# A change to a kernel

A Trainium2 kernel in raw Bass. Each change is traced through the code before it is run; then its result is given, and at the end why.

## The inputs

From the reference program:

~~~python
D_MODEL = 1024
BATCH = 1
SEQ = 1024
DEPTH = 1
DEC_BATCH = 8
DEC_SEQ = 4
PAST_LEN = 1024
PAGE_SIZE = 128
A_HEAD_DIM = 64
A_WIDTH = D_MODEL // 2
A_HEADS = A_WIDTH // A_HEAD_DIM
A_GROUPS = 2
A_HPG = A_HEADS // A_GROUPS
A_STATE = 64
A_CONV = 4
A_CONV_DIM = A_WIDTH + 2 * A_GROUPS * A_STATE
A_CHUNK = 128
B_CH = 16
B_WIDTH = D_MODEL // 2
B_GROUPS = B_WIDTH // B_CH
B_STATE = 64
C_HEAD_DIM = 64
C_WIDTH = D_MODEL // 2
C_HEADS = C_WIDTH // C_HEAD_DIM
C_KV_HEADS = 2
C_GQA = C_HEADS // C_KV_HEADS
C_KV_WIDTH = C_KV_HEADS * C_HEAD_DIM
WINDOW = 128
REL_BUCKETS = 32
REL_MAX_DIST = 128
D_FF = -(-8 * D_MODEL // (3 * 256)) * 256
N_BRANCH = 3
EPS = 1e-6
OFF_Z = 0
OFF_XBC = OFF_Z + A_WIDTH
OFF_DT = OFF_XBC + A_CONV_DIM
OFF_U = OFF_DT + A_HEADS
OFF_Q = OFF_U + B_WIDTH
OFF_K = OFF_Q + C_WIDTH
OFF_V = OFF_K + C_KV_WIDTH
OFF_GATE = OFF_V + C_KV_WIDTH
IN_COLS = OFF_GATE + N_BRANCH * D_MODEL
kernel_name = 'hybrid_ssd_s5_swa_step'
~~~

The reference program's inputs, by name, type and shape:

~~~text
x_prompt: float32 [1, 1024, 1024]
x_sample: float32 [8, 4, 1024]
state_ssd: float32 [1, 8, 8, 64, 64]
state_conv: float32 [1, 8, 3, 768]
state_s5_re: float32 [1, 8, 32, 64]
state_s5_im: float32 [1, 8, 32, 64]
cache_k: float32 [1, 8, 128, 2, 64]
cache_v: float32 [1, 8, 128, 2, 64]
norm1_w: float32 [1, 1024]
w_in: float32 [1, 1024, 5640]
conv_w: float32 [1, 4, 768]
conv_b: float32 [1, 768]
ssd_a_log: float32 [1, 8]
ssd_dt_bias: float32 [1, 8]
ssd_d: float32 [1, 8]
ssd_norm_w: float32 [1, 512]
s5_lam_re: float32 [1, 32, 64]
s5_lam_im: float32 [1, 32, 64]
s5_log_dt: float32 [1, 32]
s5_b_re: float32 [1, 32, 64, 16]
s5_b_im: float32 [1, 32, 64, 16]
s5_c_re: float32 [1, 32, 16, 64]
s5_c_im: float32 [1, 32, 16, 64]
s5_d: float32 [1, 32, 16]
s5_w_glu: float32 [1, 512, 1024]
attn_sinks: float32 [1, 8]
w_br_a: float32 [1, 512, 1024]
w_br_b: float32 [1, 512, 1024]
w_br_c: float32 [1, 512, 1024]
w_out: float32 [1, 1024, 1024]
norm2_w: float32 [1, 1024]
w_ffn_up: float32 [1, 1024, 5632]
w_ffn_down: float32 [1, 2816, 1024]
rel_bias: float32 [32, 8]
final_norm_w: float32 [1024]
~~~

## The kernel

This version passes the check below. Parts that the changes do not touch are left out, as marked.

~~~python
from contextlib import ExitStack
import math
import numpy as np
import concourse.bass as bass
from concourse import mybir
F32 = mybir.dt.float32
F32R = mybir.dt.float32r
BF16 = mybir.dt.bfloat16
ACT = mybir.ActivationFunctionType
ALU = mybir.AluOpType
AX = mybir.AxisListType
P = 128
D = 1024
SEQ = 1024
NSEQ, DSEQ = 8, 4
SMP = NSEQ * DSEQ
T = SEQ + SMP
KD = D // P
NBLK = SEQ // P
SUB = 8
CH = SEQ // SUB
CB = P // SUB
HD = 64
# ... lines 24 to 29 left out
FFN_PASSES = [6, 6, 5, 5]
# ... lines 31 to 34 left out
UNIT0, TILE0, TILE_END = {}, {}, []
_u = _m = 0
for _name, _n, _per in STAGES:
    UNIT0[_name], TILE0[_name] = _u, _m
    for _ in range(_n):
        _m += _per
        _u += 1
        TILE_END.append(_m)
# ... lines 43 to 48 stand in the diff
BHALF = 264
BW = 2 * BHALF
def buckets(dist):
    n = np.maximum(dist, 0)
    exact = NBUCKET // 2
    nf = np.maximum(n, 1).astype(np.float32)
    large = exact + (np.log(nf / np.float32(exact)) / np.float32(math.log(128 / exact))
# ... lines 56 to 92 left out
def build(nc, io):
    NG = 32
    NP = NG // 2
    UC = CH + 1 + 2 * NSEQ
    YC = CH + 1 + NSEQ
    top = ExitStack()
    ps_all = top.enter_context(nc.psum_tensor("ps", [P, 8, 512], F32))
    acc = [ps_all[:, n, :] for n in range(3)]
    bank = [ps_all[:, n, :] for n in range(8)]
    def sb(stack, name, shape, dt=F32):
        return stack.enter_context(nc.sbuf_tensor(name, shape, dt))
    def sem(name):
        return top.enter_context(nc.semaphore(name))
    HH = sb(top, "HH", [P, KD, T], F32R)
    HL = sb(top, "HL", [P, KD, T], F32R)
    WRAW = sb(top, "WRAW", [P, 2, 1024])
    WH = sb(top, "WH", [P, 2, 1024], F32R)
    WL = sb(top, "WL", [P, 2, 1024], F32R)
    GT = sb(top, "GT", [P, T])
# ... lines 112 to 147 left out
    U = sb(p1, "U", [P, NG, UC])
# ... lines 149 to 169 left out
    PX = sb(p2, "PX", [P, 12, T])
# ... lines 171 to 183 left out
    XS = sb(pd, "XS", [P, 512])
    CD = sb(pd, "CD", [P, 4, P])
    HS = sb(pd, "HS", [P, 2, 4, HD])
# ... lines 187 to 191 left out
    H0 = sb(pd, "H0", [P, NSEQ, 4, HD])
# ... lines 193 to 196 left out
    BIAS = sb(pt, "BIAS", [P, 8, 2 * P])
    BIASS = sb(pt, "BIASS", [P, 2, P + DSEQ])
    SB = sb(pt, "SB", [P, 2, 4, 2 * P])
    PT = sb(pt, "PT", [P, 2, 512])
    KS = sb(pt, "KS", [P, NSEQ, P + DSEQ])
# ... lines 202 to 204 left out
    GTB = PX[:, 8:10, :]
    MT = PX[:, 10, 0:2 * 384].rearrange("p (a c) -> p a c", a=2)
    VC = PX[:, 11, 0:NSEQ * P].rearrange("p (s d) -> p s d", s=NSEQ)
    VN = GT[0:DSEQ, 0:NSEQ * P]
# ... lines 209 to 227 left out
    def dma_sem(name):
        return sem("dma_" + name)
    et_half, vn_half = sem("exp_acum_half"), sem("v_new_half")
    conv_last, yn_ok = sem("conv_last_tap"), sem("y_a_normed")
    den_ok, den_inv, up_ok, rows_ok = sem("s5_den"), sem("s5_den_inverse"), sem("s5_powers"), sem("s5_rows_ready")
    pool_chain = sem("pool_chain")
    bsscr = nc.dram_tensor("bias_s_scratch", (8, BW_S), F32, kind="Internal").ap()
# ... lines 235 to 281 left out
    pq_done, pq_used, pn_sum = sem("x_square_done"), sem("x_square_added"), sem("x_sum_done")
    pn_root, pn_rc, pn_rs = sem("x_root_done"), sem("x_rstd"), sem("x_rstd_spread")
    s_hot = dma_sem("bucket_selection")
    s_raw = [dma_sem(f"weights{i}") for i in range(2)]
    s_high = [dma_sem(f"weights_high{i}") for i in range(2)]
    first_high = sem("first_weights_high")
    consts_ok, split_ok = sem("consts_ok"), sem("weights_split")
    acc_done = [sem(f"acc_done{n}") for n in range(3)]
    acc_free = [sem(f"acc_free{n}") for n in range(3)]
    sq_done, sq_used = sem("square_done"), sem("square_added")
    ns_done, rs_sq, yl_pool = sem("norm_sum_done"), sem("root_done"), sem("y_low_by_pool")
# ... lines 293 to 295 left out
    s_ust, s_uld, s_bc = dma_sem("u_stored"), dma_sem("u_loaded"), dma_sem("s5_params")
    u_zero, step_ok, ar_ok, mag_ok = sem("u_zeroed"), sem("s5_step"), sem("s5_ar"), sem("s5_mag")
# ... lines 298 to 303 left out
    y_mm, gelu_ok, s_gyst = sem("s5_y_done"), sem("gelu_done"), dma_sem("gelu_stored")
    fin_ok = sem("s5_final")
# ... lines 306 to 312 stand in the diff
    nac_mm, nac_ok = sem("cumsum_done"), sem("cumsum_evicted")
    tr_mm, bt_ok, xs_ok = sem("ssd_transposed"), sem("b_rows_ready"), sem("xs_ready")
# ... lines 315 to 317 left out
    yd_mm, ss_mm, ye_ok = sem("ssd_y_done"), sem("ssd_state_sum"), sem("ssd_y_evicted")
    s_h0, btm_ok = dma_sem("ssd_state_in"), sem("b_by_sequence")
    zt_ok, ya_ok = sem("z_tanh"), sem("y_a_ready")
    s_biass = dma_sem("bias_s_loaded")
    s_bias = [dma_sem(f"bias_loaded{i}") for i in range(2)]
# ... lines 323 to 326 left out
    s_ks, ks_ok, s_vc, vn_mm, vn_ok = (dma_sem("k_cache"), sem("k_all_ready"), dma_sem("v_cache"),
                                       sem("v_new_transposed"), sem("v_new_ready"))
    yh_hi, yh_lo = sem("y_high"), sem("y_low")
    s_gt = [dma_sem(f"gate_loaded{i}") for i in range(2)]
# ... lines 331 to 339 left out
    uscr = nc.dram_tensor("u_scratch", (512, T), F32, kind="Internal").ap()
    gscr = nc.dram_tensor("gelu_scratch", (512, T), F32, kind="Internal").ap()
    bscr = nc.dram_tensor("bias_scratch", (8, 2, BW_P // 2), F32, kind="Internal").ap()
    tscr = nc.dram_tensor("gate_scratch", (24, P, T), F32, kind="Internal").ap()
# ... lines 344 to 357 left out
        dict(src=lambda k: X0[:, k, :], hf=HF, weight="norm1"),
        None,
        dict(tiles=6, width=D, src=lambda k: X1[:, k, :], source_ready=x1_wait("out"), sq=[SQ5, GT], acc=AC5, hf=HF5,
             weight="norm2", stage="out"),
        dict(tiles=6, width=D, src=lambda k: X1[:, k, :], source_ready=x1_wait("down3"), sq=[SQ5, GT], acc=AC5, hf=None,
             weight="normf", stage="down3"),
# ... lines 364 to 394 left out
        for rows, c0, c1 in ((P, 0, NBLK), (SMP, NBLK, NBLK + 1)):
# ... lines 396 to 400 left out
        for rows, c0, c1 in ((P, 0, NBLK), (SMP, NBLK, NBLK + 1)):
# ... lines 402 to 469 left out
        for rows, a, b in parts:
# ... lines 471 to 476 left out
        for rows, a, b in parts:
# ... lines 478 to 529 left out
        for rows, a, b in parts:
# ... lines 531 to 553 left out
        for rows, a, b in parts:
# ... lines 555 to 629 left out
    def _(sp):
        def first_weights(u):
            if u >= 2:
                sp.wait_ge(split_ok, u - 1)
            sp.dma_start(WRAW[:, u % 2, :], io["w"][u]).then_inc(s_raw[u % 2], 16)
        def x_chunk(n, ks=range(KD)):
            c0, w = CHUNKS[n]
            for k in ks:
                sp.dma_start(X0[:, k, c0:c0 + w], io["x"][k][:, c0:c0 + w]).then_inc(x_loaded(n, k), 16)
# ... lines 639 to 646 left out
        sp.dma_start(BC[:], io["bc"]).then_inc(s_bc, 16)
        sp.dma_start(S0[:], io["s0"]).then_inc(s_bc, 16)
        for u in (4, 5, 6):
            first_weights(u)
        sp.wait_ge(s_ust, 64)
        sp.wait_ge(u_zero, 1)
        for st in range(SUB):
# ... lines 654 to 664 stand in the diff
            for st in range(SUB):
                sp.dma_start(bass.AP(tensor=gscr.tensor, offset=st * CH + 16 * T * g0, ap=[[T, 16], [16 * T, ng], [1, CH]]),
                             U[st * 16:(st + 1) * 16, g0:g0 + ng, 0:CH]).then_inc(s_gyst, 16)
            for t in range(DSEQ):
                sp.dma_start(bass.AP(tensor=gscr.tensor, offset=SEQ + t * NSEQ + 16 * T * g0,
                                     ap=[[T, 16], [16 * T, ng], [1, NSEQ]]),
                             U[t * 16:(t + 1) * 16, g0:g0 + ng, CH + 1:YC]).then_inc(s_gyst, 16)
        def gelu_load(j):
            sp.dma_start(GF[:, j, :], gscr[j * P:(j + 1) * P, :]).then_inc(s_gf, 16)
# ... lines 674 to 681 left out
        sp.wait_ge(st_mm, 4)
        sp.wait_ge(sb_mm, 1)
        sp.wait_ge(s_gyst, 36 * 16)
# ... lines 685 to 687 left out
        gelu_stores(3)
        first_weights(17)
# ... lines 690 to 700 stand in the diff
                sp.dma_start(io["y"][k][:, c0:c0 + w], X1[:, k, c0:c0 + w]).then_inc(s_out, 16)
        sp.wait_ge(s_out, 16 * N_OUT_TOTAL)
    @block.gpsimd
# ... lines 704 to 717 stand in the diff
            raw, wh = columns(WRAW[:, u % 2, :]), columns(WH[:, u % 2, :])
            pool.wait_ge(acc_done[2], TILE_END[u - 2])
            nc.gpsimd.dma_start(wh[:, :, 0:8], columns(io["w"][u])[:, :, 0:8]).then_inc(s_high[u % 2], 16)
            pool.wait_ge(s_raw[u % 2], 16 * (u // 2 + 1))
            pool.wait_ge(s_high[u % 2], 16 * (u // 2 - 3))
            nc.gpsimd.tensor_tensor(wh[:, :, 8:16], raw[:, :, 0:8], wh[:, :, 0:8].bitcast(F32),
                                    ALU.subtract).then_inc(split_ok, 1)
# ... lines 725 to 746 left out
        def unit(re, im):
            do(tt(t4[0], re, re))
            do(tt(t4[1], im, im))
            sync()
            do(tt(t4[0], t4[0], t4[1], ALU.add))
            sync()
            do(ts(t4[0], t4[0], -0.5, ALU.mult, 1.5, ALU.add))
            sync()
            do(tt(re, re, t4[0]))
            do(tt(im, im, t4[0]))
            sync()
# ... lines 758 to 870 left out
        def split_apart(u):
# ... lines 872 to 874 left out
            if u >= FIRST:
                nc.gpsimd.dma_start(wh, io["w"][u]).then_inc(s_high[u % 2], 16)
            if u >= FIRST:
                pool.wait_ge(s_high[u % 2], 16 * (u // 2 - 3))
            else:
                pool.wait_ge(first_high, u + 1)
            pool.wait_ge(s_raw[u % 2], 16 * (u // 2 + 1))
            nc.gpsimd.tensor_tensor(wl, WRAW[:, u % 2, :], wh.bitcast(F32), ALU.subtract).then_inc(split_ok, 1)
        def y_low_pool(n):
            if n is None:
                for j in range(4):
                    pool.wait_ge(yh_hi, 12 + j + 1)
                    nc.gpsimd.tensor_tensor(HL[:, j, :], PX[:, j, :], HH[:, j, :].bitcast(F32), ALU.subtract).then_inc(yl_pool, 1)
                return
            c0, w = CHUNKS[n]
            for j in range(4):
# ... lines 891 to 897 stand in the diff
            need = [None if v < 2 else TILE_END[v - 2] for v in range(UNITS)]
            apart = (*range(6), UNIT0["up0"], UNIT0["up0"] + 1)
            for v in apart[6:]:
                need[v + 2] = need[v]
            need[4:6] = 1, 2
            if u in apart:
# ... lines 904 to 908 left out
                if u == 5:
                    pool.wait_ge(acc_done[2], 4)
                    nc.gpsimd.memset(U[:, :, CH:UC], 0.0).then_inc(u_zero, 1)
# ... lines 912 to 918 left out
            if u == 6:
# ... lines 920 to 929 left out
                nc.gpsimd.tensor_copy(MASKSB[:], prm("mask_s")[0:SMP, :]).then_inc(consts_ok, 1)
                u = 9
                continue
# ... lines 933 to 939 stand in the diff
                    y_low_pool(n)
            while e > u + 1 and any(u < v < e for v in Y_LOW):
                e -= 1
            pairs = (e - u) // 2
            if pairs >= 2:
# ... lines 945 to 954 stand in the diff
        def mm3(out, k, slot, rh, rl, start, stop, apart=None):
            if apart is None:
                wh, wl = WH[:, slot, k * P:(k + 1) * P], WL[:, slot, k * P:(k + 1) * P]
            else:
                wh, wl = (a[:, k * P:(k + 1) * P] for a in high_low(apart))
# ... lines 960 to 963 left out
        def fence(inst):
            fence_set(inst)
            fence_wait()
        def fence_set(inst):
            inst.then_inc(row_tile, 1)
            fences[0] += 1
        def fence_wait():
            pe.wait_ge(row_tile, fences[0])
        def tile(no, slot, koff, nk, RH, RL, kbase=0, before=None, chunks=range(3), before_no=None):
# ... lines 973 to 982 left out
        def unit(u, slot, tiles):
            pe.wait_ge(split_ok, u + 1)
            for args, kw in tiles:
                tile(args[0], slot, *args[1:], **kw)
        def gate(g, chunks=range(3)):
            u = (UNIT0["gates1"] + g) if g < 12 else (UNIT0["gates2"] + g - 12)
            no = (TILE0["gates1"] + g) if g < 12 else (TILE0["gates2"] + g - 12)
            unit(u, u % 2, [((no, 0, KD, HH, HL), dict(chunks=chunks))])
# ... lines 991 to 995 left out
        def first_unit(name, before, pairs=4, nk=KD, RH=HH, RL=HL):
# ... lines 997 to 1080 left out
        def stt_rows(q):
            if q == 0:
                for n in range(3):
                    pe.wait_ge(acc_free[n], TILE0["gates1"] + 1)
# ... lines 1085 to 1088 left out
                for j in range(4):
                    last = nc.tensor.transpose(bank[5 + i % 2][:, j * P:(j + 1) * P], wt[:, 4 * (i % 4) + j, :], IDENT)
                last.then_inc(stt_mm, 1)
# ... lines 1092 to 1097 stand in the diff
                    last = nc.tensor.matmul(bank[7][:, c:c + 2 * NSEQ], STT[:, part, pr, :],
                                            U[:, 2 * pr:2 * pr + 2, YC:YC + NSEQ], start=True, stop=True)
            if q == 3:
                last.then_inc(sb_mm, 1)
# ... lines 1102 to 1108 stand in the diff
                pr = 4 * b + j
                for e in range(2):
                    for part in range(2):
                        last = nc.tensor.matmul(bank[3 + part][64 * e:64 * e + 64, j * CH:(j + 1) * CH],
                                                STT[:, part, pr, 64 * e:64 * e + 64], U[:, 2 * pr + e, 0:CH],
# ... lines 1114 to 1193 left out
        def dt_rows():
            for n in range(3):
                pe.wait_ge(acc_free[n], TILE0["proj"] + 7)
# ... lines 1197 to 1199 left out
            nc.tensor.matmul(bank[3][0:SMP, 64:72], DTF[0:16, SEQ:T], fold, start=True, stop=True).then_inc(dt_tr, 1)
        def dt_tile():
            u, no = DT_UNIT, TILE0["proj"] + 6
            pe.wait_ge(split_ok, u + 1)
            for n, (c0, w) in enumerate(CHUNKS):
# ... lines 1205 to 1210 left out
                last.then_inc(acc_done[n], 1)
        simple_loop("proj", 3, KD, HH, HL)
        dt_tile()
        u = DT_UNIT + 1
        unit(u, u % 2, [((TILE0["proj"] + 7, 0, KD, HH, HL), {})])
# ... lines 1216 to 1230 stand in the diff
        def ssd_chunk(n):
            smp = n == NBLK
            rows = SMP if smp else P
            cols = (lambda a: a[:, SEQ:T]) if smp else (lambda a: blk(a, n))
            tri = prm("negtri_s")[0:SMP, :] if smp else prm("negtri")
# ... lines 1236 to 1245 left out
            for i in range(4):
                nc.tensor.transpose(bank[3][0:rows, i * P:(i + 1) * P], cols(PX[:, i, :]), IDENT)
            nc.tensor.transpose(bank[4][0:rows, 0:P], cols(PX[:, 4, :]), IDENT).then_inc(tr_mm, 1)
            fence_wait()
            cb(1).then_inc(cb_mm, 1)
# ... lines 1251 to 1262 stand in the diff
                last = nc.tensor.matmul(bank[5 + g][0:rows, 0:4 * rows], IDB[0:rows, 0:rows],
# ... lines 1264 to 1270 stand in the diff
                for g in range(2):
                    last = nc.tensor.matmul(bank[3][64 * g:64 * g + 64, 0:256], BT[:, 64 * g:64 * g + 64],
                                            XD[:, 256 * g:256 * g + 256], start=True, stop=True)
# ... lines 1274 to 1302 stand in the diff
            for b in bs:
                if b % 4 == 0:
                    pe.wait_ge(btm_ok, b // 4 + 1)
                if b >= 2:
                    pe.wait_ge(h_ok, NBLK + b)
                else:
                    pe.wait_ge(xd_ok, NBLK + 1)
                for g in range(2):
                    last = nc.tensor.matmul(bank[(3, 6)[b % 2]][64 * g:64 * g + 64, 0:256],
                                            BTM[:, b % 4, 64 * g:64 * g + 64],
                                            XD[0:SMP, 256 * g:256 * g + 256], start=True, stop=True)
                last.then_inc(ss_mm, 1)
# ... lines 1315 to 1369 left out
        def branch(t, chunks):
# ... lines 1371 to 1446 left out
        for p, nf in enumerate(FFN_PASSES):
# ... lines 1448 to 1461 left out
    def _(act):
# ... lines 1463 to 1466 left out
        def outs_landed():
            act.wait_ge(s_out, 16 * outs[0])
# ... lines 1469 to 1475 left out
        def gate(g, chunks=range(3)):
            no = (TILE0["gates1"] + g) if g < 12 else (TILE0["gates2"] + g - 12)
            if g >= 1 and 0 in chunks:
                act.wait_ge(s_gst, 16 * g)
            for n in chunks:
                c0, w = CHUNKS[n]
                act.wait_ge(acc_done[n], no + 1)
                nc.scalar.activation(GT[:, c0:c0 + w], acc_of(no, n)[:, 0:w], ACT.Tanh, scale=0.5).then_inc(acc_free[n], 1)
            if 2 in chunks:
                evicted(no)
                act.dma_start(tscr[g], GT[:]).then_inc(s_gst, 16)
# ... lines 1487 to 1504 left out
        def bias_spread(rnd, piece):
# ... lines 1506 to 1510 left out
            for q in (2 * piece, 2 * piece + 1):
                cq = CB // 2 * rnd + q
                for half in range(2):
# ... lines 1514 to 1516 left out
                    for dl0, n in ((0, SUB), (SUB, SUB - 1)):
                        src = BT8[r:r + 8, at + dl0:at + dl0 + SUB * CB].rearrange("h (c d) -> h d c", d=SUB)[:, 0:n, :]
# ... lines 1519 to 1530 left out
            if rnd == 0:
                act.dma_start(bsscr, BTAB[0:8, BROUND:BROUND + BW_S]).then_inc(s_bst, 16)
        def evict_u(j, n):
            c0, w = CHUNKS[n]
            nb = min(w // P, NBLK - c0 // P)
            act.wait_ge(acc_done[n], j + 1)
            last = nc.scalar.copy(as_steps(UF[:, j, :], c0 // P, nb), as_blocks(u_bank(j, n), nb))
# ... lines 1538 to 1550 stand in the diff
        bias_rows(1)
        x_root_act(0)
# ... lines 1553 to 1613 left out
        def gelu_high(js, loaded):
            act.wait_ge(s_gf, 16 * loaded)
            for j in js:
# ... lines 1617 to 1623 stand in the diff
        high_weights(7)
        stt_rows(0)
# ... lines 1626 to 1631 stand in the diff
        taps_in_steps([3, 1, 6])
        gate(3, [2])
# ... lines 1634 to 1665 left out
        for i in range(4):
            no = TILE0["glu"] + 2 * i
            for n, (c0, w) in enumerate(CHUNKS):
                act.wait_ge(acc_done[n], no + 1)
                nc.scalar.activation(GLT[:, n, 0:w], acc[n][:, 0:w], ACT.Sigmoid).then_inc(acc_free[n], 1)
        evicted(TILE0["proj"] - 1)
        act.dma_start(SCV[:], io["scv"]).then_inc(s_scv, 16)
# ... lines 1673 to 1675 left out
        for i, dst in enumerate(dests):
# ... lines 1677 to 1684 left out
            if 8 <= i < 14:
                c = i - 8
                act.wait_ge(conv_ok, c + 1)
                if c >= 2:
                    act.wait_ge(xbc_ok, c - 1)
                nc.scalar.activation(TH[:, c % 2, :], CV[:, c % 2, :], ACT.Tanh).then_inc(th_ok, 1)
        act.wait_ge(cst_ok, 1)
        out_dma(io["conv_p"], CST[:])
        out_dma(io["conv_s"], CSS[:])
        evicted(TILE0["proj"] + 8)
# ... lines 1695 to 1706 stand in the diff
            act.wait_ge(e_mm, 2 * n + 2)
            if n >= 1:
# ... lines 1709 to 1715 left out
            act.sem_inc(et_ok, 1)
# ... lines 1717 to 1727 left out
            if smp:
                out_dma(io["ssd_p"], HS[:, 0, :, :])
            z = PX[:, 8:12, SEQ:T] if smp else PX[:, 8:12, P * n:P * n + P]
            for half in range(2):
# ... lines 1732 to 1747 stand in the diff
        gate(22, [0, 1])
        act.wait_ge(h_ok, NBLK + 1 + NSEQ)
        out_dma(io["ssd_s"], H0[:])
        gate(22, [2])
        def exps(p):
            act.wait_ge(sm_ok, p + 1)
            w = P + DSEQ if ATTN_STEPS[p] is None else 2 * P
            for i in range(4):
# ... lines 1756 to 1765 stand in the diff
                act.wait_ge(acc_done[2], TILE0["branch"] + 8)
            act.wait_ge(yc_ok, (6, 13, NSTEP)[n])
            for j in range(4):
                nc.scalar.copy(HH[:, 4 + j, c0:c0 + w], PU[:, 4 + j, c0:c0 + w]).then_inc(yh_hi, 1)
        def y_high_chunk(n):
            c0, w = CHUNKS[n]
            for j in range(4):
                nc.scalar.copy(HH[:, 4 + j, c0:c0 + w], PU[:, j, c0:c0 + w]).then_inc(yh_hi, 1)
        def load_gate(t):
            q, j = divmod(t, 8)
            if t >= 2:
                act.wait_ge(acc_free[2], TILE0["branch"] + t - 1)
            act.dma_start(GTB[:, t % 2, :], tscr[(8, 0, 16)[q] + j]).then_inc(s_gt[t % 2], 16)
        def pt_rows(p):
# ... lines 1780 to 1786 left out
            nc.scalar.copy(PT[0:k, 1, :], bank[6][0:k, :]).then_inc(pt_ok, 1)
# ... lines 1788 to 1800 left out
        outs_landed()
        act.wait_ge(vt_mm, 1)
        for i in range(2):
            nc.scalar.copy(PX[:, 7, 512 * i:512 * i + 512], bank[6 + i][:]).then_inc(vt_ok, 1)
        y_high_chunk(0)
        exps(0)
# ... lines 1807 to 1836 stand in the diff
                y_high_late(p - 13)
            if p >= 1:
                yc_rows(p)
            if ATTN_STEPS[p] is None:
                out_dma(io["kns"], KS[:, :, DSEQ:P + DSEQ])
                out_dma(io["vns"][P - DSEQ:P], VN.rearrange("p (s d) -> p s d", s=NSEQ))
# ... lines 1843 to 1847 left out
        def x_again(k):
            act.dma_start(X1[:, k, :], io["x"][k]).then_inc(s_x[k], 16)
        for t in range(17, 24):
# ... lines 1851 to 1853 left out
            if t < 21:
                k = t - 17
                act.wait_ge(acc_done[2], TILE0["branch"] + 16)
                act.wait_ge(mix_ok, 24 + 3 * (k + 1))
                nc.scalar.mul(HH[:, k, :], y_dst(k), 0.5).then_inc(mx_hi, 1)
        for n, (c0, w) in enumerate(CHUNKS):
            act.wait_ge(acc_done[n], TILE0["out"])
# ... lines 1861 to 1877 left out
        for p, nf in enumerate(FFN_PASSES):
# ... lines 1879 to 1903 left out
    def _(dve):
# ... lines 1905 to 2046 left out
        for i in range(6):
# ... lines 2048 to 2075 left out
            dve.sem_inc(conv_ok, 1)
            if i == 5:
                dve.sem_inc(cst_ok, 1)
# ... lines 2079 to 2081 left out
                conv_finish(dve, stt, i - 1)
        conv_finish(dve, stt, 5)
        dve.wait_ge(xbc_ok, 6)
# ... lines 2085 to 2093 stand in the diff
            else:
                dve.wait_ge(bt_ok, NBLK + 1)
            tt(BTM, bc(BT[0:SMP, :].unsqueeze(1), [SMP, 4, P]),
               bc(prm("seqmask", 4 * half, 4)[0:SMP, :].unsqueeze(2), [SMP, 4, P])).then_inc(btm_ok, 1)
# ... lines 2098 to 2105 left out
        for n in range(NBLK + 1):
            smp = n == NBLK
# ... lines 2108 to 2113 left out
            tt(XS[0:rows].rearrange("p (h d) -> p h d", d=HD), bank[3][0:rows].rearrange("p (h d) -> p h d", d=HD),
               bc(DTT[0:rows, 5, n, :].unsqueeze(2), [rows, 8, HD])).then_inc(xs_ok, 1)
# ... lines 2116 to 2133 left out
            tt(XD[0:rows].rearrange("p (h d) -> p h d", d=HD), XS[0:rows].rearrange("p (h d) -> p h d", d=HD),
               bc(DE[0:rows, :].unsqueeze(2), [rows, 8, HD])).then_inc(xd_ok, 1)
# ... lines 2136 to 2144 left out
            dve.sem_inc(mm_ok, 1)
            if not smp:
                hp, hn = HS[:, n % 2, :, :], HS[:, (n + 1) % 2, :, :]
                do(tt(hn, hp, bc(ET[:, :, P - 1:P], [P, 4, HD])))
                sync()
                dve.wait_ge(ss_mm, n + 1)
                tt(hn, hn, bank[3][:, 0:256].rearrange("p (k d) -> p k d", d=HD), ALU.add).then_inc(h_ok, 1)
            if smp:
                states_by_sequence(0)
# ... lines 2154 to 2160 stand in the diff
                y_square_sum_dve(n - 1)
            dve.wait_ge(zt_ok, n + 1)
            c0, c1 = (SEQ, T) if smp else (P * n, P * n + P)
            for half in range(2):
                zb = ZB[half][:, :, 0:rows]
                do(stt(zb, zb, 1.0, PX[:, 8 + 2 * half:10 + 2 * half, c0:c1], ALU.add, ALU.mult))
            sync()
            dve.wait_ge(ye_ok, n + 1)
            for half in range(2):
                y = PX[:, 2 * half:2 * half + 2, c0:c1]
# ... lines 2171 to 2176 stand in the diff
        states_by_sequence(1)
        new_states([4, 5])
        y_norm_dve(0)
# ... lines 2180 to 2182 left out
        dve.wait_ge(s_bias[1], 8 * 16)
        def maxima(p):
            a = ATTN_STEPS[p]
            smp, first = a is None, a is not None and a < 2
# ... lines 2187 to 2193 left out
            if p == 2:
                dve.wait_ge(s_bias[0], 8 * 16)
            dve.wait_ge(at_s, p + 1)
            half = 0 if smp else a % 2
            for j in range(2):
                heads = slice(4 * j + 2 * half, 4 * j + 2 * half + 2)
# ... lines 2200 to 2233 left out
        def y_low_chunk(n, late=False):
            c0, w = CHUNKS[n]
            for j in range(4):
                dve.wait_ge(yh_hi, (24 if late else 4 * n) + j + 1)
                tt(HL[:, 4 + j, c0:c0 + w], PU[:, (4 if late else 0) + j, c0:c0 + w], HH[:, 4 + j, c0:c0 + w].bitcast(F32),
                   ALU.subtract).then_inc(yh_lo, 1)
        mt = [0]
        def mix(t):
# ... lines 2242 to 2244 left out
            for n, (c0, w) in enumerate(CHUNKS):
                dve.wait_ge(acc_done[n], no + 1)
                dst = y_dst(j)[:, c0:c0 + w]
                if q == 0:
                    stt(dst, GTB[:, t % 2, c0:c0 + w], 1.0, acc[n][:, 0:w], ALU.add, ALU.mult).then_inc(acc_free[n], 1)
# ... lines 2250 to 2253 left out
                stt(twice, GTB[:, t % 2, c0:c0 + w], 1.0, acc[n][:, 0:w], ALU.add, ALU.mult).then_inc(acc_free[n], 1)
# ... lines 2255 to 2257 left out
        def sample_keys():
            dve.wait_ge(s_biass, 8 * 16)
            dve.wait_ge(s_ks, 16)
            nc.vector.tensor_copy(KS[:, :, P:P + DSEQ],
                                  PX[:, 6, SEQ:T].rearrange("p (t b) -> p b t", b=NSEQ)).then_inc(ks_ok, 1)
            for d in range(2):
                for i in range(4):
                    last = nc.vector.tensor_copy(QS[:, :, 16 * d + 4 * i:16 * d + 4 * i + 4],
                                                 PU[:, 4 + i, SEQ:T].rearrange("p (t b) -> p b t", b=NSEQ))
            last.then_inc(ks_ok, 1)
        maxima(0)
        y_low_chunk(0)
# ... lines 2270 to 2279 stand in the diff
                maxima(p + 1)
            if branch_at(p) == 4:
# ... lines 2282 to 2285 left out
        y_low_chunk(2, late=True)
# ... lines 2287 to 2326 left out
        for p, nf in enumerate(FFN_PASSES):
# ... lines 2328 to 2360 left out
def kernel(**inputs):
# ... lines 2362 to 2385 left out
    branch = []
# ... lines 2387 to 2390 left out
    down = tiles(a["w_ffn_down"][0], 0, KD)
# ... lines 2392 to 2442 left out
    h0 = a["state_ssd"][0].reshape(NSEQ, 2, 4, 64, 64).transpose(1, 4, 0, 2, 3).reshape(P, NSEQ, 4, 64)
    scv = a["state_conv"][0].reshape(NSEQ, 3, 6, P).transpose(3, 2, 1, 0)
    ks = a["cache_k"][0].reshape(NSEQ, P, P).transpose(2, 0, 1)
    vc = a["cache_v"][0].reshape(NSEQ, P, P).transpose(1, 0, 2)
# ... lines 2447 to 2452 left out
    io, arrays = {}, {}
    for name, v in ins.items():
        arrays["in_" + name] = _np.ascontiguousarray(v, dtype=f32)
        io[name] = nc.dram_tensor("in_" + name, v.shape, F32, kind="ExternalInput").ap()
    for name, shape in outs.items():
        io[name] = nc.dram_tensor("out_" + name, shape, F32, kind="ExternalOutput").ap()
# ... lines 2459 to 2477 left out
~~~

## The check

Each version is built for the chip and then run in the instruction-level simulator with its race detector on. The run must end, and the outputs must be finite and agree with the reference within bounds. A version can fail by a data race, a semaphore race, a deadlock, NaN or inf, wrong values, a read of memory that it has not written, or a refusal by the build. The simulator fills memory that was never written with NaN and refuses most reads of bytes that still belong to an earlier tile.

## Change 1, to the kernel above

~~~diff
--- before.py
+++ after.py
@@ -43,6 +43,11 @@
 UNITS = _u
 FIRST = 8
 DT_UNIT = UNIT0["proj"] + 6
+def used_columns(u):
+    for p, nf in enumerate(FFN_PASSES):
+        if UNIT0[f"down{p}"] <= u < UNIT0[f"down{p}"] + 8:
+            return nf * P
+    return 1024
 BW_P = CB * (2 * SUB - 1) * 2 * CB
 BW_S = DSEQ * (P + DSEQ)
 BROUND = BW_P // 4
@@ -306,7 +311,7 @@
     s_out = dma_sem("outputs")
     s_gst = dma_sem("gate_stored")
     s_gf, gg_hi, gg_lo = dma_sem("gelu_loaded"), sem("glu_high"), sem("glu_low")
-    s_scv, cw_ok, cst_ok, conv_ok, th_ok, xbc_ok = (dma_sem("conv_state"), sem("conv_weights"), sem("conv_tails"),
+    s_scv, us_ok, cst_ok, conv_ok, th_ok, xbc_ok = (dma_sem("conv_state"), sem("u_sample_copied"), sem("conv_tails"),
                                                     sem("conv_done"), sem("conv_tanh"), sem("xbc_ready"))
     dt_tr, dt_m, dt_e, ap_ok, ea_ok = (sem("dt_transposed"), sem("dt_minus_abs"), sem("dt_exp"), sem("dtA_ready"),
                                        sem("exp_a_log"))
@@ -654,11 +659,28 @@
             sp.dma_start(U[st * 16:(st + 1) * 16, :, 0:CH],
                          bass.AP(tensor=uscr.tensor, offset=st * CH, ap=[[T, 16], [16 * T, NG], [1, CH]])).then_inc(s_uld, 16)
         first_weights(7)
+        for t in range(DSEQ):
+            sp.dma_start(U[t * 16:(t + 1) * 16, :, CH + 1:YC],
+                         bass.AP(tensor=uscr.tensor, offset=SEQ + t * NSEQ, ap=[[T, 16], [16 * T, NG], [1, NSEQ]])
+                         ).then_inc(s_uld, 16)
         sp.wait_ge(tap_ev, 1)
         sp.dma_start(TAPS[1][0:P - 16], TAPS[0][16:P]).then_inc(s_kt, 16)
-        def weights(i, u, slot):
+        def weights(u, slot, wd):
             sp.wait_ge(split_ok, u - 1)
-            sp.dma_start(WRAW[:, slot, :], io["w"][bass.ds(u, 1)].rearrange("a p n -> (a p) n")).then_inc(s_raw[slot], 16)
+            src = io["w"][u] if isinstance(u, int) else io["w"][bass.ds(u, 1)].rearrange("a p n -> (a p) n")
+            sp.dma_start(WRAW[:, slot, 0:wd], src[:, 0:wd]).then_inc(s_raw[slot], 16)
+        def weights_of(a, b):
+            while a < b:
+                wd, e = used_columns(a), a + 1
+                while e < b and used_columns(e) == wd:
+                    e += 1
+                if e - a >= 2:
+                    with sp.Fori(0, (e - a) // 2) as i:
+                        for s in range(2):
+                            weights(i * 2 + (a + s), (a + s) % 2, wd)
+                if (e - a) % 2:
+                    weights(e - 1, (e - 1) % 2, wd)
+                a = e
         def gelu_stores(b):
             sp.wait_ge(gelu_ok, 2 * (b + 1))
             g0, ng = b * NG // 4, NG // 4
@@ -690,11 +712,30 @@
         sp.wait_ge(s_gf, 48)
         sp.wait_ge(s_gyst, 48 * 16)
         gelu_load(3)
-        with sp.Fori(9, UNITS // 2) as i:
-            for slot in range(2):
-                weights(i, i * 2 + slot, slot)
-        sp.wait_ge(split_ok, UNITS - 2)
-        sp.dma_start(WRAW[:, 0, :], io["w"][UNITS - 1]).then_inc(s_raw[0], 16)
+        weights_of(18, UNIT0["branch"] + 1)
+        def load_bias(half):
+            for s in range(SUB):
+                sp.dma_start(BIAS[s * CB:(s + 1) * CB, :, half * P:half * P + P],
+                             bass.AP(tensor=bscr.tensor, offset=half * (BW_P // 2) + (SUB - 1 - s) * CB,
+                                     ap=[[(2 * SUB - 1) * CB, CB], [BW_P, 8], [1, P]])).then_inc(s_bias[half], 16)
+        sp.wait_ge(pq_done, 3 * KD + NBLK + 1)
+        sp.wait_ge(s_out, 16 * 7)
+        load_bias(1)
+        load_bias(0)
+        weights_of(UNIT0["branch"] + 1, UNIT0["branch"] + 2)
+        sp.wait_ge(btm_ok, 2)
+        for r in range(0, P, 16):
+            sp.dma_start(BIASS[r:r + 16, :, :],
+                         bass.AP(tensor=bsscr.tensor, offset=0,
+                                 ap=[[P + DSEQ, 16], [4 * BW_S, 2], [1, P + DSEQ]])).then_inc(s_biass, 16)
+        sp.wait_ge(ns_done, 1)
+        sp.wait_ge(s_gst, 16 * 10)
+        for t in range(2):
+            sp.dma_start(GTB[:, t, :], tscr[8 + t]).then_inc(s_gt[t], 16)
+        sp.wait_ge(s_out, 16 * 8)
+        sp.dma_start(KS[:, :, 0:P], io["ks"]).then_inc(s_ks, 16)
+        sp.dma_start(VC[:], io["vc"]).then_inc(s_vc, 16)
+        weights_of(UNIT0["branch"] + 2, UNITS)
         for n, (c0, w) in enumerate(CHUNKS):
             for k in range(0, KD, 2):
                 sp.wait_ge(y_ok, KD * n + k + 1)
@@ -704,14 +745,14 @@
     def _(pool):
         nc.gpsimd.memset(ZERO[:], 0.0).then_inc(consts_ok, 1)
         pool.wait_ge(consts_ok, 1)
-        def split(u, slot, loaded, tiles_done):
+        def split(u, slot, loaded, tiles_done, wd):
             if tiles_done is not None:
                 pool.wait_ge(acc_done[2], tiles_done)
             src = io["w"][u] if isinstance(u, int) else io["w"][bass.ds(u, 1)].rearrange("a p n -> (a p) n")
-            nc.gpsimd.dma_start(WH[:, slot, :], src).then_inc(s_high[slot], 16)
+            nc.gpsimd.dma_start(WH[:, slot, 0:wd], src[:, 0:wd]).then_inc(s_high[slot], 16)
             pool.wait_ge(s_raw[slot], loaded)
             pool.wait_ge(s_high[slot], loaded - 64)
-            nc.gpsimd.tensor_tensor(WL[:, slot, :], WRAW[:, slot, :], WH[:, slot, :].bitcast(F32),
+            nc.gpsimd.tensor_tensor(WL[:, slot, 0:wd], WRAW[:, slot, 0:wd], WH[:, slot, 0:wd].bitcast(F32),
                                     ALU.subtract).then_inc(split_ok, 1)
         def split_packed(u):
             columns = lambda w: w.rearrange("p (k c) -> p k c", c=P)
@@ -891,7 +932,7 @@
                 pool.wait_ge(yh_hi, 16 + 4 * n + j + 1)
                 nc.gpsimd.tensor_tensor(HL[:, 4 + j, c0:c0 + w], PU[:, 4 + j, c0:c0 + w],
                                         HH[:, 4 + j, c0:c0 + w].bitcast(F32), ALU.subtract).then_inc(yl_pool, 1)
-        Y_LOW = {UNIT0["branch"] + 2: (None,), UNIT0["branch"] + 9: (0, 1)}
+        Y_LOW = {UNIT0["branch"] + 3: (None,), UNIT0["branch"] + 9: (0, 1)}
         s5_angles()
         u = 0
         while u < UNITS:
@@ -933,7 +974,8 @@
             e = u + 1
             if u >= 8 and u + 1 < UNITS:
                 d = need[u + 1] - need[u]
-                while e < UNITS and e not in apart and e != DT_UNIT and need[e] - need[e - 1] == d:
+                while e < UNITS and e not in apart and e != DT_UNIT and need[e] - need[e - 1] == d and \
+                        used_columns(e) == used_columns(u):
                     e += 1
             if u in Y_LOW:
                 for n in Y_LOW[u]:
@@ -945,10 +987,10 @@
                 with pool.Fori(0, pairs) as i:
                     for s in range(2):
                         v = u + s
-                        split(i * 2 + v, v % 2, i * 16 + 16 * (v // 2 + 1), i * (2 * d) + need[v])
+                        split(i * 2 + v, v % 2, i * 16 + 16 * (v // 2 + 1), i * (2 * d) + need[v], used_columns(u))
                 u += 2 * pairs
             else:
-                split(u, u % 2, 16 * (u // 2 + 1), need[u])
+                split(u, u % 2, 16 * (u // 2 + 1), need[u], used_columns(u))
                 u += 1
     @block.tensor
     def _(pe):
@@ -1092,6 +1134,7 @@
         def sample_sums(q):
             if q == 0:
                 pe.wait_ge(tap_ev, 1)
+                pe.wait_ge(us_ok, 1)
             for pr in range(4 * q, 4 * q + 4):
                 for part in range(2):
                     c = (part * NP + pr) * 2 * NSEQ
@@ -1102,7 +1145,7 @@
         def step_sums(b, half):
             if half == 0 and b == 0:
                 pe.wait_ge(stt_ev, 8)
-                pe.wait_ge(s_uld, 16 * 16)
+                pe.wait_ge(s_uld, 12 * 16)
             if half == 0 and b >= 1:
                 pe.wait_ge(ki_ok, b)
             for j in (2 * half, 2 * half + 1):
@@ -1216,15 +1259,17 @@
         dt_rows()
         simple_loop("proj", 4, KD, HH, HL, skip=8)
         u = UNIT0["proj"] + 16
-        unit(u, u % 2, [((TILE0["proj"] + 16, 0, KD, HH, HL), {})])
-        def ssd_setup():
+        unit(u, u % 2, [((TILE0["proj"] + 16, 0, KD, HH, HL), dict(chunks=[0, 1]))])
+        def ssd_cumsum():
             pe.wait_ge(ap_ok, 1)
             pe.wait_ge(gelu_ok, 8)
             pe.wait_ge(fin_ok, 5)
             nc.tensor.matmul(bank[4][:, 0:64], prm("tri"), DTT[:, 6, 0:8, :], start=True, stop=True)
             nc.tensor.matmul(bank[4][0:SMP, 64:72], prm("tri_s")[0:SMP, :], DTT[0:SMP, 6, 8, :], start=True,
                              stop=True).then_inc(nac_mm, 1)
-            gate(12, [0])
+        ssd_cumsum()
+        unit(u, u % 2, [((TILE0["proj"] + 16, 0, KD, HH, HL), dict(chunks=[2]))])
+        def ssd_setup():
             pe.wait_ge(nac_ok, 1)
             pe.wait_ge(xbc_ok, 6)
             pe.wait_ge(consts_ok, 4)
@@ -1251,12 +1296,14 @@
             for g in range(2):
                 if n >= 1:
                     pe.wait_ge(l_ok, n)
+                    if g == 1:
+                        pe.wait_ge(ye_ok, n)
                 for k in range(4):
                     last = nc.tensor.matmul(bank[5 + g][:, k * rows:(k + 1) * rows],
                                             bc(DTT[0:rows, 6, n, 4 * g + k:4 * g + k + 1], [rows, P]), tri,
                                             start=(k == 0), stop=(k == 3), skip_group_check=True)
                 last.then_inc(e_mm, 1)
-            gate(12 + n, [1] if n == 0 else [0])
+            gate(12 + n, [0])
             pe.wait_ge(et_ok, n + 1)
             for g in range(2):
                 mask = MASKSB[:] if smp else MASKB[:]
@@ -1264,7 +1311,7 @@
                                         bc(mask.unsqueeze(1), [rows, 4, rows]), start=False, stop=True,
                                         skip_group_check=True)
             last.then_inc(m_mm, 1)
-            gate(12 + n, [2] if n == 0 else [1, 2])
+            gate(12 + n, [1, 2])
             if not smp:
                 pe.wait_ge(bt_ok, n + 1)
                 pe.wait_ge(xd_ok, n + 1)
@@ -1274,29 +1321,30 @@
                 last.then_inc(ss_mm, 1)
             pe.wait_ge(mm_ok, n + 1)
             pe.wait_ge(cd_ok, n + 1)
+            if smp:
+                pe.wait_ge(s_h0, 16)
             if n >= 1:
                 pe.wait_ge(ye_ok, n)
-            for i in range(4):
-                g = i // 2
-                if i == 2:
-                    fence_set(last)
-                    if smp:
-                        gate(21, [0])
-                heads = [(2 * i + j, (2 * i + j) % 4, bank[7][64 * j:64 * j + 64, i * P:i * P + rows]) for j in range(2)]
-                for h, k, o in heads:
+            def y_at(h):
+                i, j = divmod(h, 2)
+                return bank[7 - i // 2][64 * j:64 * j + 64, (i % 2) * P:(i % 2) * P + rows]
+            for p in range(2):
+                if p == 1 and smp:
+                    gate(21, [0])
+                heads = [4 * g + 2 * p + j for j in range(2) for g in range(2)]
+                for h in sorted(heads):
                     m = L[0:rows, h, 0:rows] if not smp else LS[:, 1, h, :]
-                    nc.tensor.matmul(o, XS[0:rows, h * HD:(h + 1) * HD], m, start=True, stop=smp)
-                if i == 2:
-                    fence_wait()
+                    nc.tensor.matmul(y_at(h), XS[0:rows, h * HD:(h + 1) * HD], m, start=True, stop=smp)
                 if not smp:
-                    for h, k, o in heads:
-                        last = nc.tensor.matmul(o, HS[64 * g:64 * g + 64, n % 2, k, :], CD[64 * g:64 * g + 64, k, :],
-                                                start=False, stop=True)
+                    for h in heads:
+                        r, k = 64 * (h // 4), h % 4
+                        last = nc.tensor.matmul(y_at(h), HS[r:r + 64, n % 2, k, :], CD[r:r + 64, k, :], start=False, stop=True)
                 else:
                     for b in range(NSEQ):
-                        for h, k, o in heads:
-                            last = nc.tensor.matmul(o[:, b:SMP:NSEQ], H0[64 * g:64 * g + 64, b, k, :],
-                                                    CD[64 * g:64 * g + 64, 0, k * SMP + b:(k + 1) * SMP:NSEQ],
+                        for h in heads:
+                            r, k = 64 * (h // 4), h % 4
+                            last = nc.tensor.matmul(y_at(h)[:, b:SMP:NSEQ], H0[r:r + 64, b, k, :],
+                                                    CD[r:r + 64, 0, k * SMP + b:(k + 1) * SMP:NSEQ],
                                                     start=False, stop=True, skip_group_check=True)
             last.then_inc(yd_mm, 1)
         def sample_states(bs):
@@ -1538,13 +1586,9 @@
             if w > nb * P:
                 last = nc.scalar.copy(UF[:, j, SEQ:T], u_bank(j, n)[:, nb * P:w])
             last.then_inc(acc_free[n], 1)
-        def load_u():
-            act.wait_ge(s_ust, 64)
-            act.wait_ge(u_zero, 1)
-            for t in range(DSEQ):
-                src = bass.AP(tensor=uscr.tensor, offset=SEQ + t * NSEQ, ap=[[T, 16], [16 * T, NG], [1, NSEQ]])
-                act.dma_start(U[t * 16:(t + 1) * 16, :, CH + 1:YC], src).then_inc(s_uld, 16)
-                act.dma_start(U[(t + 4) * 16:(t + 5) * 16, :, YC:UC], src).then_inc(s_uld, 16)
+        def u_sample_copy():
+            act.wait_ge(s_uld, 12 * 16)
+            nc.scalar.copy(U[P // 2:P, :, YC:UC], U[0:P // 2, :, CH + 1:YC]).then_inc(us_ok, 1)
         x_squares_act(0, range(KD))
         nc.scalar.activation(SF("unused_root")[:, 0:1], ZERO[:], ACT.Sqrt)
         bias_rows(0)
@@ -1617,7 +1661,6 @@
                 nc.scalar.copy(as_blocks(GGH[:, j, :], NBLK), as_steps(GF[:, j, :], 0, NBLK))
                 nc.scalar.copy(GGH[:, j, SEQ:T], GF[:, j, SEQ:T]).then_inc(gg_hi, 1)
         gate(0, [0, 1])
-        load_u()
         gate(0, [2])
         high_weights(6)
         gate(1)
@@ -1626,6 +1669,7 @@
         for n in range(3):
             gate(2, [n])
             stt_rows(n + 1)
+        u_sample_copy()
         gate(3, [0])
         taps_in_steps([7, 5])
         gate(3, [1])
@@ -1695,12 +1739,13 @@
         out_dma(io["kp"], blk(PX[:, 6, :], NBLK - 1))
         out_dma(io["vp"], blk(PX[:, 7, :], NBLK - 1))
         act.wait_ge(xbc_ok, 6)
-        outs_landed()
-        act.dma_start(H0[:], io["h0"]).then_inc(s_h0, 16)
         for n in range(NBLK + 1):
             smp = n == NBLK
             rows = SMP if smp else P
             act.wait_ge(cb_mm, n + 1)
+            if n == 1:
+                outs_landed()
+                act.dma_start(H0[:], io["h0"]).then_inc(s_h0, 16)
             if n >= 1:
                 act.wait_ge(ss_mm, n)
             nc.scalar.copy(BT[0:rows, :], bank[4][0:rows, 0:P]).then_inc(bt_ok, 1)
@@ -1732,16 +1777,8 @@
                 last = nc.scalar.activation(ZB[half][:, :, 0:rows], z[:, 2 * half:2 * half + 2, :], ACT.Tanh, scale=0.5)
             last.then_inc(zt_ok, 1)
             gate(12 + n)
-        def load_bias(half):
-            for s in range(SUB):
-                act.dma_start(BIAS[s * CB:(s + 1) * CB, :, half * P:half * P + P],
-                              bass.AP(tensor=bscr.tensor, offset=half * (BW_P // 2) + (SUB - 1 - s) * CB,
-                                      ap=[[(2 * SUB - 1) * CB, CB], [BW_P, 8], [1, P]])).then_inc(s_bias[half], 16)
         gate(21, [0])
         y_square_act(NBLK)
-        outs_landed()
-        load_bias(1)
-        load_bias(0)
         gate(21, [1])
         y_roots_act()
         gate(21, [2])
@@ -1756,10 +1793,11 @@
                 v = SB[:, p % 2, i, 0:w]
                 nc.scalar.activation(v, v, ACT.Exp, bias=SM[:, p % 2, 1, i:i + 1], accum_out=SM[:, p % 2, 3, i:i + 1])
             nc.scalar.activation(SM[:, p % 2, 4, :], SM[:, p % 2, 2, :], ACT.Exp).then_inc(ex_ok, 1)
-        def y_high_ssd():
-            act.wait_ge(yn_ok, 12)
-            for j in range(4):
-                nc.scalar.copy(HH[:, j, :], PX[:, j, :]).then_inc(yh_hi, 1)
+        def y_high_ssd(j):
+            if j == 0:
+                act.wait_ge(yn_ok, 12)
+                act.wait_ge(acc_done[2], TILE0["branch"])
+            nc.scalar.copy(HH[:, j, :], PX[:, j, :]).then_inc(yh_hi, 1)
         def y_high_late(n):
             c0, w = CHUNKS[n]
             if n == 0:
@@ -1807,30 +1845,26 @@
         gate(23, [1])
         y_high_chunk(1)
         gate(23, [2])
-        y_high_chunk(2)
         pt_rows(0)
-        for r in range(0, P, 16):
-            act.dma_start(BIASS[r:r + 16, :, :],
-                          bass.AP(tensor=bsscr.tensor, offset=0,
-                                  ap=[[P + DSEQ, 16], [4 * BW_S, 2], [1, P + DSEQ]])).then_inc(s_biass, 16)
-        load_gate(0)
-        load_gate(1)
         exps(1)
         yc_rows(0)
-        y_high_ssd()
-        act.wait_ge(s_gst, 24 * 16)
-        for i in range(2):
-            nc.scalar.copy(VN[:, 512 * i:512 * i + 512], bank[5][32 * i:32 * i + DSEQ, :]).then_inc(vn_half, 1)
-        act.wait_ge(vn_half, 2)
-        act.sem_inc(vn_ok, 1)
-        act.dma_start(KS[:, :, 0:P], io["ks"]).then_inc(s_ks, 16)
-        act.dma_start(VC[:], io["vc"]).then_inc(s_vc, 16)
+        y_high_chunk(2)
+        def v_new_rows():
+            act.wait_ge(s_gst, 24 * 16)
+            for i in range(2):
+                nc.scalar.copy(VN[:, 512 * i:512 * i + 512], bank[5][32 * i:32 * i + DSEQ, :]).then_inc(vn_half, 1)
+            act.wait_ge(vn_half, 2)
+            act.sem_inc(vn_ok, 1)
         for p in range(NSTEP):
             t = branch_at(p)
             if p >= 1:
                 pt_rows(p)
             if 1 <= p < NSTEP - 1:
                 exps(p + 1)
+            if p == 1:
+                v_new_rows()
+            if 2 <= p < 6:
+                y_high_ssd(p - 2)
             if t is not None and 1 <= t < 15:
                 load_gate(t + 1)
             if p in (13, 14):
@@ -2085,9 +2119,7 @@
         dve.wait_ge(nac_mm, 1)
         do(nc.vector.tensor_copy(DTT[:, 7, 0:8, :], bank[4][:, 0:64].rearrange("p (a b) -> p a b", b=8)))
         nc.vector.tensor_copy(DTT[0:SMP, 7, 8, :], bank[4][0:SMP, 64:72]).then_inc(nac_ok, 1)
-        dve.wait_ge(s_out, 16 * 6)
         nc.vector.memset(HS[:, 0, :, :], 0.0).then_inc(h_ok, 1)
-        dve.wait_ge(s_h0, 16)
         def states_by_sequence(half):
             if half == 1:
                 dve.wait_ge(ss_mm, NBLK + 4)
@@ -2154,7 +2186,7 @@
             dve.wait_ge(yd_mm, n + 1)
             for i in range(4):
                 xi = PX[:, i, SEQ:T] if smp else blk(PX[:, i, :], n)
-                yi = bank[7][:, i * P:i * P + rows]
+                yi = bank[7 - i // 2][:, (i % 2) * P:(i % 2) * P + rows]
                 last = stt(xi, xi, prm("ssd_d", i, 1), yi, ALU.mult, ALU.add)
             last.then_inc(ye_ok, 1)
             if n >= 1:
@@ -2171,6 +2203,7 @@
                 last = stt(y, y, 0.5, ZB[half][:, :, 0:rows], ALU.mult, ALU.mult)
             last.then_inc(ya_ok, 1)
         y_square_sum_dve(NBLK)
+        dve.wait_ge(s_h0, 16)
         new_states([0, 1])
         y_recip_dve()
         new_states([2, 3])
@@ -2270,10 +2303,11 @@
         probs(0)
         maxima(1)
         y_low_chunk(1)
-        y_low_chunk(2)
         for p in range(NSTEP):
             if p >= 1:
                 probs(p)
+            if p == 1:
+                y_low_chunk(2)
             if p == 3:
                 sample_keys()
             if 1 <= p < NSTEP - 1:
~~~

### Trace

1. The hunks, in order.
- a. `used_columns(u)`: `nf * P` for units `down{p}`, else 1024.
- b. Semaphore `cw_ok` renamed `us_ok`.
- c. SP loads sample `U[.., CH+1:YC]` on `s_uld`; `weights_of` with width `wd`.
- d. SP takes over `load_bias`, `BIASS`, `GTB[0..1]`, `KS`, `VC` loads, with new waits.
- e. Pool `split` narrowed to `0:wd`; `Y_LOW` key branch+2 becomes branch+3; runs break on width.
- f. PE `sample_sums` waits `us_ok`; `s_uld` wait 256 becomes 192.
- g. `ssd_cumsum` moved between chunks of proj tile 16; `gate(12)` chunks regrouped.
- h. PE y output spread over `bank[7]` and `bank[6]`, fences removed, waits on `ye_ok`, `s_h0`.
- i. ACT `load_u` replaced by `u_sample_copy`; `H0` load moved to `n == 1`.
- j. ACT `y_high_ssd(j)`, `v_new_rows`, `y_high_chunk(2)` reordered.
- k. DVE drops `s_out` wait, moves `s_h0` wait, reads the new banks, delays `y_low_chunk(2)`.

2. Narrowed weights. Widths are 768, 768, 640, 640. A down pass has `nf` k-tiles and `mm3` reads `WH[:, slot, k*P:(k+1)*P]`, so k < nf stays inside `0:wd`; the down loop itself is left out. Each unit still adds 16 to `s_raw[u%2]`, with slot `(a+s)%2`, equal to u%2 since `i*2` is even. Units 18 to UNITS-1 each load once behind `split_ok >= u-1`. Pool runs break where the width changes, so `used_columns(u)` holds for the whole `Fori`. Counts agree.

3. `us_ok`. Any surviving use of `cw_ok` would be in lines left out; none is printed.

4. `s_uld`. Before: 8 + 8 DMAs, 256. Now 8 + 4 on SP, 192, and both waiters (`step_sums`, `u_sample_copy`) ask for the full 192. The sample loads follow `s_ust >= 64` and `u_zero >= 1` on SP. With CH=128, YC=137, UC=145: old loads put step t at partitions (t+4)*16, columns 137:145; the copy moves partitions 0:64, columns 129:137, to 64:128, columns 137:145. Same data, start partitions 0 and 64, 64 lanes, shapes [64,32,8] on both sides. `sample_sums` reads `YC:YC+NSEQ` after `us_ok`. The copy stands after `stt_rows(3)` on ACT and needs only SP's loads, which precede `sp.wait_ge(tap_ev, 1)`, so no cycle forms.

5. `ssd_cumsum` writes `bank[4][:, 0:72]` earlier. `dt_rows` uses `bank[3]`, proj tiles use `acc` (banks 0 to 2). `ap_ok` must rise without chunk 2 of tile 16; it descends from `dt_tr`, eight tiles earlier; its producer is left out. `gate(12)` now runs `[0]` then `[1, 2]` at n=0, all three chunks once.

6. New y layout. `y_at(h)`: h=0,1 bank 7 column 0; h=2,3 bank 7 column 128; h=4,5 bank 6 column 0; h=6,7 bank 6 column 128; j picks partitions 0:64 or 64:128. DVE reads i=0,1 from bank 7, i=2,3 from bank 6, columns `(i%2)*P`: a match. p=0 handles heads 0,4,1,5; p=1 heads 2,6,3,7. In one p the four `start=True` matmuls hit four distinct bank and partition-half pairs, so none clears another's bits, and the `start=False` matmuls accumulate before p=1 clears. Row tile 0 (`HS[0:64]`) writes only bank 7, row tile 64 only bank 6, so the rule of the Trainium skill, "PSUM — Partial Sum Buffer", against two row tiles in one bank is kept without the fence. `gate(21, [0])` uses `acc`.

7. Bank 6 is shared with the `e_mm` matmuls (`bank[5+g]`). Can they overwrite y before DVE reads it? At n≥1, g=1 waits `ye_ok >= n`, raised after the four `stt` reads of chunk n-1. In the other direction, y(n) writes bank 6 after `mm_ok >= n+1`; the readers of banks 5 and 6 after `m_mm` raise `l_ok`, and the link from `l_ok` to `mm_ok` is in left-out lines; `mm_ok` already guarded the read of `L` by these matmuls. `sample_states` writes bank 6 at b=1, waiting only `btm_ok >= 1` and `xd_ok >= 9`. `btm_ok` 1 comes from `states_by_sequence(0)`, which DVE issues at n=8 before `dve.wait_ge(yd_mm, 9)` and before reading `bank[6][:, 0:32]` and `[:, 128:160]`.

8. Following that. On PE, b=0 writes `bank[3][.., 0:256]`, b=1 writes `bank[6][64g:64g+64, 0:256]` with `start=True`, covering columns 0:32 and 128:160 on all partitions. Before the change the sample y lay wholly in bank 7, so `sample_states` needed no `ye_ok` wait, and the diff adds none to its printed body: `if b >= 2: h_ok ... else: pe.wait_ge(xd_ok, NBLK + 1)`. The `h_ok >= NBLK + b` wait covers b≥2 only: `h_ok` is 9 after the loop and reaches 10 by `new_states([0, 1])`, after `ye_ok` 9. For b=1 nothing printed reaches `ye_ok >= 9`: `xd_ok` 9 and `btm_ok` 1 both rise before DVE's eviction. The call site of `sample_states([0, 1])` is left out. In the passing order DVE runs `new_states([0, 1])` after the loop; PE calls come after `ssd_chunk(8)`, possibly with `gate(21, ..)` chunks between. Those wait on `acc_free` from ACT: `gate(21, [1])` needs chunk 1 of gate 20, which ACT frees in `gate(12 + n)` at n=8 after `zt_ok` 9. Whether ACT waits there on `ye_ok` is left out; the wait for `ZB` reuse would reach `ya_ok` 8 only. The diff shows no change at the call site. If instead the call preceded y(8), y would overwrite states in bank 6 before `new_states` reads them. On the printed lines, the PE write of bank 6 at b=1 and the DVE read for i=2,3 of the sample chunk are unordered.

9. `HS` memset without `s_out >= 96`. It follows `xbc_ok >= 6` and `nac_mm`. What `HS` aliases is left out; the six outputs read `CST`, `CSS`, `PX`, and two earlier ones. A possible race, not shown.

10. `H0`. Loaded at n=1 after `outs_landed()`; PE waits `s_h0` at n=8, DVE before `new_states`. Both readers are covered.

11. SP loads. `s_out >= 112` is the full count through `ssd_p`; the eighth output (`ssd_s`) issues after `h_ok >= 17`, which needs PE `sample_states`, not `BIAS`, so the wait may be met by a mix only if `ssd_s` flies beside `ssd_p`; the passing `outs_landed` no longer stands between them, which leaves a possible semaphore race on `s_out` at 112 and on `s_gst` at 160 (later stores each wait `16*g`, so that one is serial). `GTB` is `PX[:, 8:10]`, the z tiles; `ns_done >= 1` follows the squares, which follow `ya_ok`. `KS`/`VC` wait `s_out >= 128`; the ninth output needs `KS`.

12. Reordered `yh_hi`. Order stays chunk 0,1,2 (1 to 12), then ssd 13 to 16, so `12 + j + 1` and `4n + j + 1` hold. `y_high_ssd(0)` waits the last gate tile before overwriting `HH[:, 0:4]`. `y_low_pool(None)` at branch+3 needs ACT at p=5, while branch+2 is already split; `branch_at` is left out, no cycle shows.

13. Weighing. The firmest fault is step 8: the sample y moved into bank 6, and `sample_states` b=1 writes that bank with no printed wait on `ye_ok >= 9`. It rests on missing order, not timing, so a race detector should report it on any schedule, unless the unseen call site supplies the order. The `HS` memset and the `s_out` count rank below as possible only. The forecast is a data race on PSUM bank 6.

Verdict before the run: it fails with a data race (chance of passing: 36 in 100).

### Result

The version failed with a data race.

~~~text
PsumBankConflict: PSUM bank conflict (core 0): PE WRITE(ps) and the earlier DVE READ(ps) both use PSUM bank 6, partitions 0-31, and nothing orders them: the earlier instruction is DVE instruction #693 and engine PE is only synchronized with DVE instructions through #689.
Prior Instruction I-12370 : DVE TensorScalarPtr out=[dt.float32@PX_set+4192:[[12672, 128], [1, 32]]] in=[dt.float32@PX_set+4192:[[12672, 128], [1, 32]], dt.float32@PRM_set+814:[[923, 128], [1, 1]], dt.float32@ps_set+3200:[[4096, 128], [1, 32]]] op0=AluOpType.mult reverse0=False op1=AluOpType.add reverse1=False apply_transpose=False is_tensor_scalar_addr=False is_scalar_tensor_tensor=True is_tensor_tensor_scan=False negate_second_output=False  update:S[ssd_y_evicted]++1
Current Instruction I-5253 :  PE Matmult wait:S[xd_ready]>=9 out=[dt.float32@ps_set+3072:[[4096, 64], [1, 256]]] in=[dt.float32@XD_set:[[512, 32], [1, 256]], dt.float32@L_set+640:[[1024, 32], [1, 64]]] start_tensor_calc=True stop_tensor_calc=True tile_size=(32, 64) tile_position=(0, 0) 
~~~

## Trying a fix

Step 8 found it: DVE #693 reads `ps+3200` (bank 6, i=3, sample chunk) and raises `ye_ok`; PE's b=1 write at `ps+3072` waits only `xd_ok` 9. PE needs `ye_ok >= NBLK + 1`. Step 11's doubt about the eighth `s_out` increment is met too, with `outs_landed()`.

~~~diff
--- before.py
+++ after.py
@@ -1356,4 +1356,6 @@
                 else:
                     pe.wait_ge(xd_ok, NBLK + 1)
+                    if b == 1:
+                        pe.wait_ge(ye_ok, NBLK + 1)
                 for g in range(2):
                     last = nc.tensor.matmul(bank[(3, 6)[b % 2]][64 * g:64 * g + 64, 0:256],
@@ -1785,4 +1787,5 @@
         gate(22, [0, 1])
         act.wait_ge(h_ok, NBLK + 1 + NSEQ)
+        outs_landed()
         out_dma(io["ssd_s"], H0[:])
         gate(22, [2])
~~~

The ninth `ye_ok` increment follows all four y reads and needs only `yd_mm` 9. The reported DVE read waited for that, so the PE write stands after it in program order and the wait should not deadlock. `outs_landed()` waits only for outputs already issued. The remaining risk is a second fault hidden so far: the loads moved to SP reuse memory and read scratch whose guards are partly left out. A pass is likelier than not. Chance of passing: 69 in 100.

The patched version passed the check.

The pass confirms the `ye_ok` wait: a cure for b=1, giving up an overlap of that write with the last y eviction; the patched version was not run on a chip. `outs_landed()` orders `ssd_s` after the earlier outputs' landing. If, as step 11 reads it, 112 counts the outputs through `ssd_p`, the eighth increment does no harm when it is ordered after SP's wait for 112 or after the increments which that wait counts. The count and the body of `out_dma` are in left-out lines, and no run showed `outs_landed()` necessary.

## Why change 1 failed

The Trainium skill, "PSUM — Partial Sum Buffer", has software guard PSUM by bank and quadrant with semaphores between engines. The same `sample_states` lines stood in the passing kernel: there y lay wholly in `bank[7]`, which `sample_states` never writes.

A chip could be harmed (not run). Columns 0:256 cover the y at 0:32 and 128:160, so y can be overwritten before it is read, and that page reports a collision error and wrong reads.

The trace in hindsight. Step 8 decided it. Its call-site doubt rested on left-out lines; the message shows no order came from there.

Step 6 misses the `XS` matmuls of the sample chunk. They read partitions 0 to 31, so they run in a row tile at row 0, and for heads 4 to 7 they write bank 6 just ahead of the `H0[64:128]` matmuls from row 64. Its claim that the rule against two row tiles in one bank is kept is therefore not shown there. The passing kernel had the same pair in bank 7 with no fence set between them, and the check reported neither.

Step 9's count adds up: `conv_p` and `conv_s` read `CST` and `CSS`, and `kp` and `vp` read `PX`, so two earlier outputs, in left-out lines, make the removed wait's six. Step 11's "full count through `ssd_p`" takes 112 as seven outputs, a total resting on left-out lines.

The patched version keeps the `HS` memset without its wait, the `s_gst` wait at 160 and the reordered `yh_hi`, so the check finds no fault at those points of steps 9, 11 and 12. It adds `outs_landed()` before `ssd_s`, so its pass does not settle step 11's doubt about `s_out` at 112. Steps 3, 5 and 7 also leaned on left-out lines.

To carry over. When a matmul output moves into a PSUM bank that other PE code already writes, list every PE writer of that bank, including functions the diff leaves alone. Check that each write that follows a new read in the same bank and quadrant is ordered after that read, for instance by a wait on the semaphore the last read raises or on one that a later compute instruction of that engine raises, not on one that engine raises earlier.
